# A change to a kernel

A Trainium2 kernel in Tile. Each change is traced through the code before it is run; then its result is given, and at the end why.

## The inputs

From the reference program:

~~~python
D_MODEL = 1024
BATCH = 1
SEQ = 1024
DEPTH = 1
GRID_W = 64
CTX_LEN = 256
D_SSD = D_MODEL
SSD_HEADDIM = 64
SSD_HEADS = D_SSD // SSD_HEADDIM
SSD_GROUPS = 4
SSD_HEADS_PER_GROUP = SSD_HEADS // SSD_GROUPS
SSD_STATE = 128
CONV_W = 5
CHUNK = 128
CONV_DIM = D_SSD + 2 * SSD_GROUPS * SSD_STATE
D_FOURIER = D_MODEL // 2
FOURIER_GROUPS = 4
FOURIER_CH = D_FOURIER // FOURIER_GROUPS
D_MIX = D_SSD + D_FOURIER
D_PROJ = D_SSD + CONV_DIM + 2 * SSD_HEADS + D_FOURIER
N_EXPERT_GROUPS = 4
EXPERTS_PER_GROUP = 8
N_EXPERTS = N_EXPERT_GROUPS * EXPERTS_PER_GROUP
TOP_K_INNER = 2
D_EXPERT = D_MODEL // 2
EXPERT_BLOCK = 128
EPS = 1e-6
kernel_name = 'hybrid_ssd_fourier_hmoe_dit_block'
_drawn_inputs = setup_inputs
def setup_inputs(seed: int = 0) -> dict:
    key = jax.random.key(seed)
    ks = jax.random.split(key, 26)
    f32 = jnp.float32
    def nrm(k, shape, scale):
        return jax.random.normal(k, shape, f32) * scale
    def gain(k, shape):
        return 1.0 + 0.05 * jax.random.normal(k, shape, f32)
    dt0 = jnp.exp(jax.random.uniform(ks[10], (DEPTH, 2, SSD_HEADS), f32,
                                     math.log(1e-3), math.log(1e-1)))
    dt_bias = dt0 + jnp.log(-jnp.expm1(-dt0))
    a_log = jnp.log(jax.random.uniform(ks[11], (DEPTH, 2, SSD_HEADS), f32, 1.0, 16.0))
    return {
        'x': nrm(ks[0], (BATCH, SEQ, D_MODEL), 1.0),
        'c': nrm(ks[1], (BATCH, D_MODEL), 1.0),
        'ctx': nrm(ks[2], (BATCH, CTX_LEN, D_MODEL), 1.0),
        'c_ctx': nrm(ks[3], (D_MODEL,), 1.0),
        'w_mod': nrm(ks[4], (DEPTH, D_MODEL, 6 * D_MODEL), D_MODEL ** -0.5),
        'b_mod': nrm(ks[5], (DEPTH, 6 * D_MODEL), 0.02),
        'norm1': gain(ks[6], (DEPTH, D_MODEL)),
        'w_in': nrm(ks[7], (DEPTH, D_MODEL, D_PROJ), D_MODEL ** -0.5),
        'conv_w': nrm(ks[8], (DEPTH, CONV_W, CONV_DIM), CONV_W ** -0.5),
        'conv_b': nrm(ks[9], (DEPTH, CONV_DIM), 0.02),
        'dt_bias': dt_bias,
        'a_log': a_log,
        'd_skip': gain(ks[12], (DEPTH, SSD_HEADS)),
        'ssd_norm': gain(ks[13], (DEPTH, D_SSD)),
        'w_four': nrm(ks[14], (DEPTH, FOURIER_GROUPS, FOURIER_CH, FOURIER_CH), FOURIER_CH ** -0.5),
        'w_out': nrm(ks[15], (DEPTH, D_MIX, D_MODEL), D_MIX ** -0.5),
        'norm2': gain(ks[16], (DEPTH, D_MODEL)),
        'w_rg': nrm(ks[17], (DEPTH, D_MODEL, N_EXPERT_GROUPS), D_MODEL ** -0.5),
        'b_rg': nrm(ks[18], (DEPTH, N_EXPERT_GROUPS), 0.01),
        'w_re': nrm(ks[19], (DEPTH, N_EXPERT_GROUPS, D_MODEL, EXPERTS_PER_GROUP), D_MODEL ** -0.5),
        'b_re': nrm(ks[20], (DEPTH, N_EXPERT_GROUPS, EXPERTS_PER_GROUP), 0.01),
        'w_eg': nrm(ks[21], (DEPTH, N_EXPERTS, D_MODEL, D_EXPERT), D_MODEL ** -0.5),
        'w_eu': nrm(ks[22], (DEPTH, N_EXPERTS, D_MODEL, D_EXPERT), D_MODEL ** -0.5),
        'w_ed': nrm(ks[23], (DEPTH, N_EXPERTS, D_EXPERT, D_MODEL), D_EXPERT ** -0.5),
        'final_norm': gain(ks[24], (D_MODEL,)),
    }
def setup_inputs(seed=0):
    import zlib
    import numpy as np
    out = dict(_drawn_inputs(seed))
    spreads = {}
    factors = {'d_skip': 5.047, 'b_rg': 3.161, 'b_re': 3.959}
    for name, (base, spread) in spreads.items():
        noise = np.random.default_rng([zlib.crc32(name.encode()), seed]).standard_normal(out[name].shape)
        drawn = base * np.exp(spread * noise) if base else spread * noise
        out[name] = jnp.asarray(drawn.astype(out[name].dtype))
    for name, factor in factors.items():
        out[name] = (out[name] * factor).astype(out[name].dtype)
    return out
~~~

## The kernel

This version passes the check below. Parts that the changes do not touch are left out, as marked.

~~~python
import itertools
from contextlib import ExitStack
import concourse.bass as bass
import concourse.tile as tile
from concourse import mybir
from concourse._compat import with_exitstack
F32 = mybir.dt.float32
F32R = mybir.dt.float32r
I32 = mybir.dt.int32
AF = mybir.ActivationFunctionType
ALU = mybir.AluOpType
AX = mybir.AxisListType
PSUM = bass.MemoryType.PSUM
DRAM = bass.MemoryType.DRAM
P = 128
D = 1024
KT = D // P
L = 1024
LC = 256
NQ = (L + LC) // P
NLAT = L // P
EPS = 1e-6
COL_XS, COL_B, COL_C, COL_DT, COL_F = 1024, 2048, 2560, 3072, 3104
NE = 32
K0 = 2
NFIX = 3
BIG = (3, 4, 5, 0, 6, 7, 1, 8, 2)
FEW = (2,) * 9
LAST = (9, 10, 11)
ROWS = [128] * 8 + [96] * 4 + [64] * 12 + [32] * 6 + [128] * K0
TWO = (64, 32)
NX = 20
NRAW = 12
NPRE = (10, 12)
AHEAD = 2
NSPL = 4
XBUFS = {"xe": 5, "ae": 5}
TINY = 1.0e-37
@with_exitstack
def block_kernel(ctx: ExitStack, tc: tile.TileContext, A):
    nc = tc.nc
    V, S, G, T = nc.vector, nc.scalar, nc.gpsimd, nc.tensor
    const = ctx.enter_context(tc.tile_pool(name="const", bufs=1))
    ps = ctx.enter_context(tc.tile_pool(name="ps", bufs=8, space=PSUM))
    dram = ctx.enter_context(tc.tile_pool(name="dram", bufs=1, space=DRAM))
    def bank(shape=(P, 512)):
        t = ps.tile([P, 512], F32, name="bank", tag="bank")
        return t[: shape[0], : shape[1]]
    def row_ap(ap, n, parts=P):
        return bass.AP(tensor=ap.tensor, offset=ap.offset, ap=[[0, parts], [1, n]])
# ... lines 51 to 54 left out
    rows = begin.enter_context(tc.tile_pool(name="rows", bufs=1, side="right"))
# ... lines 56 to 59 left out
    ident = identr.bitcast(F32)
# ... lines 61 to 68 left out
    for nm, n in (("norm1", 8), ("ssd_norm", 8), ("conv_b", 16), ("conv_w", 80), ("b_mod", 16)):
        src = A[nm]
# ... lines 71 to 73 left out
    cols = const.tile([P, 144], F32, name="cols")
# ... lines 75 to 95 left out
    ones = const.tile([P, P], F32, name="ones")
# ... lines 97 to 132 left out
    yb = dram.tile([2 * L, D], F32, name="yb")
    def load_w():
        if nload[0] == len(order):
            return
        col, n = order[nload[0]]
# ... lines 138 to 156 left out
    def proj(out, w, n, hhi, hlo, t0, t1, step=KT):
# ... lines 158 to 184 left out
    def weave(*parts):
        parts = [[iter(g), w, 0.0] for g, w in parts]
# ... lines 187 to 198 left out
    def mod_slices(slices):
# ... lines 200 to 209 left out
        def finish(s, acc):
            pt = bank((P, 4))
            for i in range(4):
                T.matmul(pt[:, i:i + 1], acc[:, i * P:(i + 1) * P], ones[:, 0:1], start=True, stop=True)
            cs = slice(4 * s, 4 * s + 4)
            V.tensor_add(mcols[:, cs], pt, bcols[:, cs])
            if s in (4, 5):
                V.scalar_tensor_tensor(mcols[:, cs], mcols[:, cs], 1.0, bcols[:, 4 * s + 16:4 * s + 20],
                                       op0=ALU.add, op1=ALU.mult)
# ... lines 219 to 277 left out
        pt = bank((P, len(qs) * P))
# ... lines 279 to 283 left out
        S.activation(dhi, pt, AF.Identity, bias=bmod[:, j, k:k + 1], scale=amod[:, j, k:k + 1])
# ... lines 285 to 331 left out
    for _ in mod_cols(1):
# ... lines 333 to 339 left out
        pt = bank()
# ... lines 341 to 352 left out
    def latent_h():
        for hf in range(2):
# ... lines 355 to 358 left out
            for k in range(KT):
                if hf == 0 and k == 4:
                    norm_in(6, NQ)
                ts = slice(hf * 512, (hf + 1) * 512)
# ... lines 363 to 367 left out
        pt = bank((P, LC))
# ... lines 369 to 391 left out
    def dt_path(dp):
# ... lines 393 to 403 left out
        W = NQ * 32
        pt = bank((P, W))
# ... lines 406 to 411 left out
        ex = dp.tile([P, W], F32, name="dt_e")
        S.activation(ex, v, AF.Abs)
        S.activation(ex, ex, AF.Exp, scale=-1.0)
# ... lines 415 to 427 left out
        V.scalar_tensor_tensor(acc, acc, 2.0, sr, op0=ALU.add, op1=ALU.mult)
# ... lines 429 to 434 left out
        cs, tot = bank((P, W)), bank((P, W))
# ... lines 436 to 466 left out
    def context_states(cw):
        prev = None
        def finish(g, pss):
            h0 = cw.tile([P, 2, 256], F32, name="h0c")
            for d in range(2):
                V.tensor_mul(hv(h0[:, d, :]), hv(pss[0][:, d * 256:(d + 1) * 256]),
                             hb(dec[:, d, 1 if d == 0 else 0, 4 * g:4 * g + 4]))
                V.tensor_add(h0[:, d, :], h0[:, d, :], pss[1][:, d * 256:(d + 1) * 256])
            nc.sync.dma_start(H0_d[:, g], h0)
# ... lines 476 to 492 left out
    def proj_group(g, st):
        st["xs"] = [ga.tile([P, L], F32, name=f"xsT{m}", bufs=2) for m in range(2)]
        st["C"] = ga.tile([P, L], F32, name="CT", bufs=2)
        todo = []
        for col, key in zip(group_cols(g), ("x0", "x1", "B", "C")):
# ... lines 498 to 600 left out
    def ssd_group(g, st):
# ... lines 602 to 620 left out
        def step(dst, src, d, c):
            pt = bank((P, 256))
            T.matmul(pt, tok[:, c, 256:384], xds.pop((d, c)), start=True, stop=True)
            V.tensor_mul(hv(dst), hv(src), hb(dec[:, d, c + 2, h4]))
            V.tensor_add(dst, dst, pt)
            return 0.43
# ... lines 627 to 659 left out
        def off(c):
            po = bank()
# ... lines 662 to 676 left out
        def gate(j, m):
            pt = bank()
            for i in range(4):
                T.transpose(pt[:, i * P:(i + 1) * P], tok[:, j * 4 + i, m * P:(m + 1) * P], ident)
            ts = slice(j * 512, (j + 1) * 512)
            yt = wk.tile([P, 512], F32, name="yt")
            V.scalar_tensor_tensor(yt, st["xs"][m][:, ts], dsk[:, 2 * g + m:2 * g + m + 1], pt, op0=ALU.mult,
                                   op1=ALU.add)
            V.tensor_mul(yt, yt, st["z"][m][:, ts])
            nc.sync.dma_start(gy_d[2 * g + m, :, ts], yt)
            return 0.43
        last = NLAT - 1
# ... lines 689 to 692 left out
        for i in range(last):
# ... lines 694 to 696 left out
            yield step(Hs[:, c - 1, :], hbwd(c), 1, c)
# ... lines 698 to 705 left out
        for c in range(NLAT):
            yield off(c)
            if c < last:
                if c + 1 < last:
                    scale_x(0, c + 1)
                yield step(Hs[:, c, :], hf[-1], 0, c)
                hf.append(Hs[:, c, :])
# ... lines 713 to 730 left out
    sts = [dict() for _ in range(4)]
# ... lines 732 to 735 left out
    ga = ga_ctx.enter_context(tc.tile_pool(name="ga", bufs=1, side="right"))
    dtc = ctx.enter_context(ExitStack())
    dp = dtc.enter_context(tc.tile_pool(name="dtp", bufs=1))
# ... lines 739 to 744 left out
    for g in range(4):
        nxt, w = [proj_z(g, sts[g])], 2
        if g < 3:
            nxt.append(proj_group(g + 1, sts[g + 1]))
# ... lines 749 to 756 left out
    late = ctx.enter_context(tc.tile_pool(name="late", bufs=1))
    g2row = late.tile([P, D], F32, name="g2row")
    NTAB = NE + NFIX + NX
    gate_t = late.tile([P, NTAB], F32, name="gate_t")
    tabs = late.tile([P, 2 * NE], F32, name="tabs")
    idx_t = late.tile([P, NTAB], I32, name="idx_t")
    idx_x = late.tile([P, NTAB], I32, name="idx_x")
    perm = late.tile([1, NE], I32, name="perm")
    first = late.tile([1, K0], I32, name="first")
    noe = late.tile([1, NX + 1], I32, name="noe")
    iot = late.tile([P, NE], F32, name="iot")
    nc.scalar.dma_start(iot, A["k_iota"])
    iotp = late.tile([P, P], F32, name="iotp")
    nc.scalar.dma_start(iotp, A["k_iotp"])
    sid = late.tile([P, 2, 2 * NLAT], F32, name="sid")
    nc.scalar.dma_start(sid, A["k_tok"])
    oh = late.tile([P, NLAT, 2, NE], F32, name="oh")
    posj = late.tile([P, NLAT, 2], F32, name="posj")
    gates = late.tile([P, NLAT, 2], F32, name="gates")
    base = late.tile([P, NLAT + 1, NE], F32, name="base")
    moe_ctx = ctx.enter_context(ExitStack())
    raw_pool = moe_ctx.enter_context(tc.tile_pool(name="raw", bufs=1))
    places_free = list(range(NRAW))
    def new_raw(shape, dt=F32):
        n = places_free.pop(0)
        return n, raw_pool.tile(shape, dt, name="e_raw", tag=f"e_raw{n}")
# ... lines 783 to 786 left out
    xb = dram.tile([L, D], F32, name="xb")
    hb2 = dram.tile([L, D], F32, name="hb2")
    wo = [new_raw([P, 2, 2, 512], F32R)[1] for _ in range(NRAW)]
    places_free.extend(range(NRAW))
    wo_raw = {}
    def load_wo(j, pool, tag, bufs, eng):
        n, k2 = j // 6, j % 6 * 2
        wo_raw[j] = pool.tile([P, 2, 512], F32, name="wo_raw", tag=tag, bufs=bufs)
        eng.dma_start(wo_raw[j], A["w_out"][0, k2 * P:(k2 + 2) * P, n * 512:(n + 1) * 512]
# ... lines 796 to 807 left out
    def tokens(g):
        edge, pab = specs.pop(g)
        ft = fo.tile([P, L], F32, name="ft", bufs=2)
        pa, pb, pn = bank(), bank(), bank((P, 1))
        for s, pt in enumerate((pa, pb)):
# ... lines 813 to 822 left out
        T.matmul(pn, edge[:, 0, :], ones[0:1, 0:1], start=False, stop=True)
# ... lines 824 to 831 left out
    mh, reds, rss, x1s, x1Ts, sq2s, parts, acc = {}, {}, {}, {}, {}, {}, {}, {}
    def split_mix(src, c, n, pool):
        mlo = pool.tile([P, n, P], F32R, name=f"mlo{n}")
        mx = mlo.bitcast(F32)
        nc.sync.dma_start(mx, src[:, :, c * P:(c + 1) * P].rearrange("k p t -> p k t"))
# ... lines 837 to 847 left out
    def prep_rs(c):
        pr = bank((P, 1))
        T.matmul(pr, reds.pop(c), ones[:, 0:1], start=True, stop=True)
        rss[c] = opl.tile([P, 1], F32, name="rs")
        rsqrt_mean(rss[c], pr, D, 4 * EPS, opl)
# ... lines 853 to 885 left out
    xgp = moe_ctx.enter_context(tc.tile_pool(name="xgp", bufs=1, side="right"))
    xgs = [xgp.tile([P, D], F32, name=f"xg{i}") for i in range(2)]
    op = phase2.enter_context(tc.tile_pool(name="op", bufs=1, side="right"))
    ow = phase2.enter_context(tc.tile_pool(name="ow", bufs=2, side="right"))
    wr = op.tile([P, KT, 36], F32, name="wr")
    nc.sync.dma_start(wr[:, :, 0:4], A["w_rg"][0].rearrange("(k p) g -> p k g", p=P))
    for g in range(4):
        nc.sync.dma_start(wr[:, :, 4 + 8 * g:12 + 8 * g], A["w_re"][0, g].rearrange("(k p) e -> p k e", p=P))
    br = op.tile([P, 36], F32, name="br")
    nc.sync.dma_start(br[:, 0:4], row_ap(A["b_rg"], 4))
    nc.sync.dma_start(br[:, 4:36], row_ap(A["b_re"], 32))
    def prep_four(c):
        split_mix(four_d, c, 4, ow)
        x1s[c] = ow.tile([P, D], F32, name="x1", bufs=3)
# ... lines 900 to 907 left out
    for j, nm in ((0, "g1row"), (2, "a2row"), (1, "s2row")):
        row[j] = op.tile([P, D], F32, name=nm)
        with tc.issue_after(last_load.ins):
            nc.sync.dma_start(row[j], mod_d[j:j + 1, :].to_broadcast([P, D]))
    g1row, s2row, a2row = row[0], row[1], row[2]
    mcol = mcols[:, 8:24]
    wra = op.tile([P, KT, 36], F32, name="wra")
    def router_weights():
        V.tensor_tensor(wra, wr, mcol[:, 8:16, None].to_broadcast([P, KT, 36]), op=ALU.mult)
        pt = bank((P, 36))
        for k in range(KT):
            T.matmul(pt, mcol[:, k:k + 1].to_broadcast([P, P]), wr[:, k, :], start=(k == 0), stop=(k == KT - 1))
        V.tensor_add(br, br, pt)
    strict = op.tile([P, P], F32, name="strict")
    V.tensor_sub(strict, tri[:, 0, :], ident)
    V.memset(base[:, 0, :], 0.0)
    for t in xgs:
        G.memset(t, 0.0)
    def mix_in(c, cs, t):
        V.tensor_mul(t, t, g1row[:, cs])
        V.tensor_add(x1s[c][:, cs], x1s[c][:, cs], t)
    MT = 0.65
    def product(units):
        for c, n, part in units:
            if (c, 8) in mh:
                parts[c] = mh.pop((c, 8)) + mh.pop((c, 4))
                sq2s[c] = ow.tile([P, 2], F32, name="sq2", bufs=3)
            ks = range(8, 12) if part else range(0, 8)
            pt = acc[n, part] = bank()
            if (c, n, part) == (NLAT - 1, 1, 1):
                t = ow.tile([P, 512], F32, name="mixt")
                V.tensor_scalar_mul(t, acc[n, 0], rss[c])
                mix_in(c, slice(n * 512, (n + 1) * 512), t)
            for k in ks:
                w = wo[6 * n + k // 2]
                T.matmul(pt, parts[c][k][0], w[:, 0, k % 2], start=(k == ks[0]), stop=False)
                T.matmul(pt, parts[c][k][0], w[:, 1, k % 2], start=False, stop=False)
                T.matmul(pt, parts[c][k][1], w[:, 0, k % 2], start=False, stop=(k == ks[-1]))
                yield MT
            if part:
                cs = slice(n * 512, (n + 1) * 512)
                t = ow.tile([P, 512], F32, name="mixt")
                if (c, n, part) == (NLAT - 1, 1, 1):
                    for i in range(2):
                        ci = slice(n * 512 + i * 256, n * 512 + (i + 1) * 256)
# ... lines 953 to 955 left out
                else:
                    S.activation(t, acc[n, 0], AF.Copy, scale=rss[c])
                    V.tensor_add(t, t, pt)
                    mix_in(c, cs, t)
                S.activation(t, x1s[c][:, cs], AF.Square, accum_out=sq2s[c][:, n:n + 1])
    def second_norm(c):
        ts = slice(c * P, (c + 1) * P)
        x1, sq2 = x1s[c], sq2s[c]
        nc.sync.dma_start(xb[ts, :], x1)
        V.tensor_add(sq2[:, 0:1], sq2[:, 0:1], sq2[:, 1:2])
        rsqrt_mean(sq2[:, 1:2], sq2[:, 0:1], D, EPS, ow)
    def second_mod(c):
        ts = slice(c * P, (c + 1) * P)
        x1, sq2 = x1s[c], sq2s[c]
        h2 = ow.tile([P, D], F32, name="h2", bufs=1)
        V.scalar_tensor_tensor(h2, x1, sq2[:, 1:2], a2row, op0=ALU.mult, op1=ALU.mult)
        h2p = ow.tile([P, D], F32, name="h2p", bufs=1)
        (V if c < NLAT - 1 else G).tensor_tensor(h2p.rearrange("t (k p) -> t p k", p=P),
                                                 h2.rearrange("t (p k) -> t p k", p=P),
                                                 s2row.rearrange("t (p k) -> t p k", p=P), op=ALU.add)
        nc.sync.dma_start(hb2[ts, :], h2p)
    def turn(c, halves=(0, 1)):
        if 0 in halves:
            x1Ts[c] = ow.tile([P, KT, P], F32, name="x1T")
        for j in halves:
            pt = bank()
            for i in range(4):
                k = j * 4 + i
                T.transpose(pt[:, i * P:(i + 1) * P], x1s[c][:, k * P:(k + 1) * P], ident)
            S.activation(x1Ts[c][:, j * 4:(j + 1) * 4, :].rearrange("p k t -> p (k t)"), pt, AF.Copy)
    lgp, lgs, boths, slotp = {}, {}, {}, {}
    def router(c, halves=(0, 1)):
        if 0 in halves:
            lgp[c] = bank((P, 36))
        pt = lgp[c]
        for j in halves:
            for k in range(4 * j, 4 * j + 4):
                T.matmul(pt, x1Ts[c][:, k, :], wra[:, k, :], start=(k == 0), stop=(k == KT - 1))
# ... lines 994 to 1007 left out
        V.tensor_reduce(m, vals, axis=AX.X, op=ALU.max)
        t = rt(n, name + "_t")
        V.tensor_tensor(t, vals, bc(m, n), op=ALU.is_lt)
        V.scalar_tensor_tensor(t, t, 64.0, io(n), op0=ALU.mult, op1=ALU.add)
        ix = rt(1, name + "_i")
        V.tensor_reduce(ix, t, axis=AX.X, op=ALU.min)
        return m, ix
    def token_rows(cs):
        V.tensor_scalar(idx_x[:, cs], idx_t[:, cs], 4 * L - 1 - L, None, op0=ALU.bitwise_and)
    def route(r):
        c0 = 2 * r
        lg = lgs.pop(r)
# ... lines 1020 to 1025 left out
        V.tensor_reduce(pg, eg, axis=AX.X, op=ALU.add)
        V.reciprocal(pg, pg)
        og = rt(4, "og")
        V.tensor_tensor(og, io(4), bc(ig, 4), op=ALU.is_equal)
# ... lines 1030 to 1038 left out
        V.tensor_tensor(o1, io(8), bc(i1, 8), op=ALU.is_equal)
# ... lines 1040 to 1044 left out
        V.tensor_tensor(o2, io(8), bc(i2, 8), op=ALU.is_equal)
        zs = rt(1, "zs")
        V.tensor_reduce(zs, es, axis=AX.X, op=ALU.add)
        V.reciprocal(zs, zs)
        V.tensor_tensor(es, es, bc(zs, 8), op=ALU.mult)
        pj = rt(2, "pj")
        st8 = rt(8, "st8")
        for j, o in enumerate((o1, o2)):
# ... lines 1053 to 1055 left out
        V.tensor_reduce(ps2, pj, axis=AX.X, op=ALU.add)
        V.reciprocal(ps2, ps2)
        V.tensor_tensor(ps2, ps2, pg, op=ALU.mult)
        V.tensor_tensor(gates[:, c0:c0 + 2, :], pj, bc(ps2, 2), op=ALU.mult)
        eid = rt(2, "eid")
        for j, ix in enumerate((i1, i2)):
            V.scalar_tensor_tensor(eid[:, :, j:j + 1], ig, 8.0, ix, op0=ALU.mult, op1=ALU.add)
        ohr = oh[:, c0:c0 + 2]
        for j in range(2):
            V.tensor_tensor(ohr[:, :, j, :], io(NE), bc(eid[:, :, j:j + 1], NE), op=ALU.is_equal)
# ... lines 1066 to 1068 left out
    def places(r):
        c0 = 2 * r
        ohr = oh[:, c0:c0 + 2]
        bothf = boths.pop(r).rearrange("p c e -> p (c e)")
        pp = bank((P, 4 * NE))
        T.matmul(pp[:, 0:2 * NE], strict, bothf, start=True, stop=True)
        T.matmul(pp[:, 2 * NE:], ones, bothf, start=True, stop=True)
# ... lines 1076 to 1088 left out
        for i in range(2):
            for j in range(2):
                V.tensor_scalar(ohs[:, i, j], iotp, posj[:, c0 + i, j:j + 1], None, op0=ALU.is_equal)
        slotp[r] = ohs, rv
    def tables_of(r):
        ohs, rv = slotp.pop(r)
# ... lines 1095 to 1103 left out
    w_g, w_u, w_d = A["w_eg"][0], A["w_eu"][0], A["w_ed"][0]
    def load_part(e, i):
        w = (w_g, w_u, w_d)[i // 2]
        w = w[e] if isinstance(e, int) else w[bass.ds(e, 1)].rearrange("o k n -> (o k) n")
        place, raw = new_raw([P, 4, 512])
        if i < 4:
            load = nc.sync.dma_start(raw, w.rearrange("(p k) n -> p k n", p=P)[:, i % 2 * 4:i % 2 * 4 + 4, :])
        else:
            load = nc.sync.dma_start(raw.rearrange("p (k j) n -> p k (j n)", j=2),
                                     w[i % 2 * 2 * P:(i % 2 + 1) * 2 * P, :].rearrange("(k p) n -> p k n", p=P))
        loads.append(load.ins)
        if len(loads) > AHEAD:
            tc.add_manual_dep(load.ins, loads[-1 - AHEAD].name,
                              mybir.DependencyInfo(mybir.DependencyClass.Sync, mybir.DependencyReason.DATA),
                              reason="loads in flight")
        return place, raw
    steps = [[NE - K0 + e] for e in range(K0)]
    groups = [list(range(K0))]
    few = iter(range(LAST[-1] + 1, NE - K0))
    for r, m in zip(BIG, FEW):
        groups.append(list(range(len(steps), len(steps) + 1 + m)))
        steps += [[r, NE + r] if r < NFIX else [r]] + [[next(few)] for _ in range(m)]
    groups.append(list(range(len(steps), len(steps) + len(LAST))))
    steps += [[r] for r in LAST]
    assert len(steps) == NE
    def units_of(group):
        if len(group) == 2:
            b, f = group
            return [(b, 0), (f, 0), (b, 1), (f, 1), (b, 2), (f, 2)]
        if group == groups[-1]:
            return [(st, u) for u in range(3) for st in group]
# ... lines 1135 to 1145 stand in the diff
                regs[st] = nc.values_load(perm[0:1, col:col + 1], engines=[mybir.EngineType.SP], min_val=0,
                                          max_val=NE - 1)
            weights[st, i] = load_part(regs.get(st, st), i)
    def done(st, i):
        if weights[st, i][0] is None:
            return
        places_free.append(weights[st, i][0])
        load_ahead()
    CW = 24 * MT
    N1 = NLAT - 2
    first_c = [(0, n, part) for part in range(2) for n in range(2)]
    mid_c = [[(c, n, part) for n in range(2) for part in range(2)] for c in range(1, N1)]
    last_c = [(c, n, part) for n in range(2) for c in (N1, N1 + 1) for part in range(2)]
    def end_tile(c):
        second_norm(c)
        if c < NLAT - 1:
            second_mod(c)
        if c + 2 < NLAT:
            prep_ssd(c + 2)
            prep_four(c + 2)
    tasks = []
    def at(t, f, *args):
        tasks.append((t, f, args))
    at(6.5 * MT, prep_rs, 0)
    at(15.5 * MT, router_weights)
    for c in range(N1):
        t = c * CW
        at(t + 20.5 * MT, prep_rs, c + 1)
        t += CW
        at(t + MT, end_tile, c)
        at(t + 8.0, turn, c)
        at(t + 10.5, router, c)
        if c % 2:
            at(t + 10.6, route, c // 2)
            at(t + CW + 8.0, places, c // 2)
            at(t + CW + 13.0, tables_of, c // 2)
    t = N1 * CW
    at(t + 2.0, prep_rs, N1 + 1)
    at(t + 1.5 * CW + MT, end_tile, N1)
    for c, h, dt in ((N1, 0, 0.5), (N1 + 1, 0, 1.0), (N1, 1, 1.5)):
        at(t + dt * CW + 5.0, turn, c, [h])
        at(t + dt * CW + 7.0, router, c, [h])
# ... lines 1188 to 1190 left out
    for dt in itertools.chain(*(product(u) for u in (first_c, *mid_c, last_c))):
        now += dt
        while tasks and tasks[0][0] <= now + 0.01:
            _, f, args = tasks.pop(0)
            f(*args)
    second_norm(NLAT - 1)
    for _, f, args in tasks:
        f(*args)
    nc.sync.dma_start(g2row, mod_d[3:4, :].to_broadcast([P, D]))
    load_ahead(K0, NPRE[0])
    turn(NLAT - 1, [1])
    router(NLAT - 1, [1])
    route(3)
    second_mod(NLAT - 1)
    load_ahead(K0, NPRE[1])
    places(3)
    tables_of(3)
    V.tensor_scalar(idx_t[:, NE - K0:NE], tabs[:, 0:K0], sid[:, 1, 0:1], None, op0=ALU.add)
    token_rows(slice(NE - K0, NE))
    V.tensor_copy(gate_t[:, NE - K0:NE], tabs[:, NE:NE + K0])
    phase2.close()
    mp = moe_ctx.enter_context(tc.tile_pool(name="moe", bufs=2))
    def tmp(shape, name, dt=F32):
        return mp.tile(shape, dt, name=name, bufs=1)
    def sums(row, name):
        t = tmp([P, 2, NE], name)
        V.tensor_copy(t[:, 0], row)
        for i, d in enumerate((1, 2, 4, 8, 16)):
# ... lines 1219 to 1222 left out
    def rows_of(col):
        return ROWS[col] if col < NE else P
    last_gather = [None]
    taken = itertools.count()
    def rows_at(src, idx, n, xg, last=L - 1):
        i = G.indirect_dma_start(out=xg[:n], out_offset=None, in_=src, bounds_check=last, oob_is_err=False,
                                 in_offset=bass.IndirectOffsetOnAxis(ap=idx[:n], axis=0))
        last_gather[0] = i.ins
        return xg[:n]
    def gather(col):
        return rows_at(hb2, idx_x[:, col:col + 1], rows_of(col), xgs[next(taken) % len(xgs)])
    def rank_experts():
        eye = ident[0:NE, 0:NE]
        key, t = tmp([NE, NE], "rk_k"), tmp([NE, NE], "rk_t")
        V.scalar_tensor_tensor(key, base[0:NE, NLAT, :], float(NE), iot[0:NE], op0=ALU.mult, op1=ALU.subtract)
# ... lines 1238 to 1240 left out
        V.tensor_reduce(kc, t, axis=AX.X, op=ALU.add)
        V.tensor_scalar(t, key, kc, None, op0=ALU.is_gt)
        V.tensor_reduce(rc, t, axis=AX.X, op=ALU.add)
        pm = tmp([NE, NE], "rk_p")
        V.tensor_scalar(pm, iot[0:NE], rc, None, op0=ALU.is_equal)
        pc = tmp([NE, 1], "rk_pc")
        V.tensor_scalar_add(pc, sid[0:NE, 1, 0:1], -2.0 * L)
        pt = bank((NE, 2 * P))
        for i in range(2):
            T.transpose(pt[:, i * P:(i + 1) * P], tabs[:, i * NE:(i + 1) * NE], ident)
# ... lines 1251 to 1258 left out
        V.tensor_scalar(idx_t[:, 0:n], pp[:, 0:n], sid[:, 1, 0:1], None, op0=ALU.add)
        token_rows(slice(0, n))
# ... lines 1261 to 1263 left out
        for v, g in itertools.groupby([2 * P] * NFIX + ROWS[NFIX:]):
# ... lines 1265 to 1269 left out
        V.tensor_reduce(cc, cap, axis=AX.X, op=ALU.add)
        return rc, cc
    def more_tables(rc, cc):
        t = tmp
        NO = NFIX + NX
        pr = bank((P, 2 * NE))
        for i, c in enumerate((rc, cc)):
            T.matmul(pr[:, i * NE:(i + 1) * NE], c.to_broadcast([NE, P]), ident[0:NE, 0:NE], start=True, stop=True)
# ... lines 1278 to 1281 left out
        V.tensor_sub(ov, base[:, NLAT, :], rk[:, 1])
        V.tensor_scalar_add(ovi, ov, 127.0)
        V.tensor_scalar(ovi, ovi, 7, None, op0=ALU.arith_shift_right)
# ... lines 1285 to 1289 left out
        cmp, oc, pj = t([NX, NE], "cmp"), t([NX, 1], "oc"), t([NX, 1], "opj")
        V.tensor_scalar_add(pj, sid[0:NX, 1, 0:1], -2.0 * L)
        V.tensor_scalar(cmp, ob[0:NX], pj, None, op0=ALU.is_le)
        V.scalar_tensor_tensor(cmp, inc[0:NX], pj, cmp, op0=ALU.is_gt, op1=ALU.mult)
        V.tensor_mul(cmp, cmp, iot[0:NX])
        V.tensor_reduce(oc, cmp, axis=AX.X, op=ALU.add)
        yield
        po = bank((1, NX))
        T.matmul(po, oc, ident[0:NX, 0:NX], start=True, stop=True)
        oef = t([1, NX + 1], "oef")
        V.tensor_copy(oef[:, 0:NX], po)
        V.tensor_copy(oef[:, NX:], inc[0:1, NE - 1:NE])
        V.tensor_copy(noe, oef)
        yield
        N2 = NLAT * 2
# ... lines 1305 to 1307 left out
        for i, row in enumerate((rk[:, 0], rk[:, 1], ob)):
# ... lines 1309 to 1311 left out
            xs3.append(x)
# ... lines 1313 to 1317 left out
        V.tensor_scalar(bi, bi, 7, None, op0=ALU.arith_shift_right)
        V.tensor_copy(bf, bi)
        slot = t([P, N2], "ovsl")
        V.scalar_tensor_tensor(slot, bf, -128.0, xc, op0=ALU.mult, op1=ALU.add)
        xq, g2 = t([P, N2], "ovxq"), t([P, N2], "ovg2")
        V.scalar_tensor_tensor(xq, xo, NFIX + 1.0, bf, op0=ALU.add, op1=ALU.add)
        V.scalar_tensor_tensor(xq, bf, 0.0, xq, op0=ALU.is_ge, op1=ALU.mult)
        V.tensor_scalar(g2, xr, float(NFIX), None, op0=ALU.is_lt)
        V.scalar_tensor_tensor(g2, bf, -1.0, g2, op0=ALU.is_equal, op1=ALU.mult)
        V.scalar_tensor_tensor(g2, xr, 1.0, g2, op0=ALU.add, op1=ALU.mult)
# ... lines 1328 to 1333 left out
        for m in range(0, N2, 4):
            px = bank((P, 2 * NO))
            for n in range(m, m + 4):
                ohx = mp.tile([P, NO], F32, name="ohx")
                V.tensor_scalar(ohx, iot[:, 0:NO], xq[:, n:n + 1], None, op0=ALU.is_equal)
                ohs = mp.tile([P, P], F32, name="ohs")
                V.tensor_scalar(ohs, iotp, slot[:, n:n + 1], None, op0=ALU.is_equal)
                rv = mp.tile([P, 2, NO], F32, name="rv")
# ... lines 1342 to 1349 left out
        V.tensor_scalar(idx_t[:, NE:], acc[:, 0:NO], sid[:, 1, 0:1], None, op0=ALU.add)
        token_rows(slice(NE, NTAB))
        V.tensor_copy(gate_t[:, NE:], acc[:, NO:])
    def split(raw, k):
        hi = mp.tile([P, 2, 512], F32R, name="e_hi", bufs=NSPL)
        lo = mp.tile([P, 2, 512], F32R, name="e_lo", bufs=NSPL)
        w = raw[:, k:k + 2, :]
        S.activation(hi, w, AF.Copy)
        V.tensor_tensor(lo, w, hi.bitcast(F32), op=ALU.subtract)
        return hi, lo
    def kind_of(cols):
        return "three" if len(cols) > 1 else "two" if rows_of(cols[0]) in TWO else "one"
    def turned(src, kind, name, kt, whole=None):
        n = src.shape[0]
        def new(part, m, dt):
            t = mp.tile([P, kt, P], dt, name=name + part, tag=name, bufs=XBUFS[name])
            return t.rearrange("p k t -> p (k t)")[:, 0:kt * m].rearrange("p (k t) -> p k t", t=m)
        if kind == "one":
            whole = new("w", n, F32) if whole is None else whole
        elif kind == "two":
            whole = new("b", 2 * n, F32R)
            hi, lo = whole[:, :, 0:n], whole[:, :, n:2 * n]
        else:
            hi, lo = new("h", n, F32R), new("l", n, F32R)
        for j in range(0, kt, 4):
            pt = bank((P, 4 * n))
            for i in range(4):
                T.transpose(pt[:, i * n:(i + 1) * n], src[:, (j + i) * P:(j + i + 1) * P], ident[:n, :n])
            pt = pt.rearrange("p (k t) -> p k t", t=n)
            if kind == "one":
                S.activation(whole[:, j:j + 4, :], pt, AF.Copy)
            else:
                S.activation(hi[:, j:j + 4, :], pt, AF.Copy)
                V.tensor_sub(lo[:, j:j + 4, :], pt, hi[:, j:j + 4, :].bitcast(F32))
        return (whole,) if kind == "one" else (hi, lo, whole)
    def mm(out, kind, x, k, w, i, first, last):
        if kind == "one":
# ... lines 1387 to 1400 left out
    def rows_bank(kind, x):
        return bank(((x[2] if kind == "two" else x[0]).shape[2], 512))
    def folded(pt, t):
        n = t.shape[0]
        if pt.shape[0] == n:
            return pt
        S.activation(t, pt[n:2 * n], AF.Copy)
        V.tensor_add(t, t, pt[0:n])
        return t
    def half_up(kind, xs, st, i0, mid):
        pts = [rows_bank(kind, x) for x in xs]
        for k2 in range(0, KT, 2):
            part = i0 + k2 // 4
            raw = weights[st, part][1]
            w = raw[:, k2 % 4:k2 % 4 + 2, :] if kind == "one" else split(raw, k2 % 4)
            for x, pt in zip(xs, pts):
                for i in range(2):
                    mm(pt, kind, x, k2 + i, w, i, k2 + i == 0, k2 + i == KT - 1)
            if k2 % 4:
                done(st, part)
            if k2 == 4:
# ... lines 1422 to 1429 stand in the diff
        for k in range(4):
            raw = weights[st, 4 + k // 2][1]
            w = raw[:, k % 2 * 2:k % 2 * 2 + 2, :] if kind == "one" else split(raw, k % 2 * 2)
            for n in range(2):
                for a, pt in zip(as_, pts[n]):
                    mm(pt, kind, a, k, w, n, k == 0, k == 3)
            if k % 2:
                done(st, 4 + k // 2)
            if k == 1:
                mid()
        for n in range(2):
            ns = slice(n * 512, (n + 1) * 512)
            for col, y, pt in zip(cols, ys, pts[n]):
                m = rows_of(col)
                V.scalar_tensor_tensor(y[:, ns], folded(pt, y[:, ns]), gate_t[:m, col:col + 1], g2row[:m, ns],
                                       op0=ALU.mult, op1=ALU.mult)
        return list(zip(cols, ys))
    def put_rows(dst, idx, col, y, last):
        return G.indirect_dma_start(
            out=dst, out_offset=bass.IndirectOffsetOnAxis(ap=idx[:rows_of(col), col:col + 1], axis=0), in_=y,
            in_offset=None, bounds_check=last, oob_is_err=False)
    def keep_rows(col, y):
        put_rows(yb, idx_t, col, y, 2 * L - 1)
    def up_gate(pg, n):
        t = mp.tile([P, 512], F32, name="e_t", bufs=5)[:n]
        S.activation(t, folded(pg, t), AF.Silu)
        return t
    def up_prod(t, pu):
        n = t.shape[0]
        a = mp.tile([P, 512], F32, name="e_a", tag="e_t", bufs=5)[:n]
        V.tensor_mul(a, t, folded(pu, a))
        return a
    class Expert:
        def __init__(self, st, cols):
            self.st, self.cols, self.kind = st, cols, kind_of(cols)
        def fetch(self):
            self.rows = [gather(c) for c in self.cols]
        def turn_x(self):
            self.xs = [turned(x, self.kind, "xe", KT) for x in self.rows]
        def turn_a(self):
            self.ats = [turned(a, self.kind, "ae", 4) for a in self.as_]
        def unit(self, u, mid):
            if u == 0:
                pg = half_up(self.kind, self.xs, self.st, 0, mid)
                self.ts = [up_gate(p, rows_of(c)) for p, c in zip(pg, self.cols)]
            elif u == 1:
                pu = half_up(self.kind, self.xs, self.st, 2, mid)
# ... lines 1477 to 1483 stand in the diff
    for st in groups[0]:
        experts[st].fetch()
    xgs.append(mp.tile([P, D], F32, name="xg", bufs=1))
    V.memset(xgs[-1], 0.0)
    for e in range(K0):
        with tc.issue_after(last_gather[0]):
            G.memset(first[:, e:e + 1], e)
        regs[e] = nc.values_load(first[:, e:e + 1], engines=[mybir.EngineType.SP], min_val=0, max_val=NE - 1)
    load_ahead(K0)
    tables = more_tables(*rank_experts())
    load_ahead()
    for st in groups[0]:
        experts[st].turn_x()
    def run_group(n, group, then, beside):
        late = []
        held = 0
        for st in then:
            held += len(steps[st])
            if held <= len(xgs):
                experts[st].fetch()
            else:
                late.append(experts[st].fetch)
        units = units_of(group)
        at_mid = {}
        for st in group:
            u = units.index((st, 1)) + 1
            at_mid.setdefault(u, []).append(experts[st].turn_a)
        for i, st in enumerate(then):
            at_mid.setdefault(max(len(units) - len(group) + i - 1, 0), []).extend([experts[st].turn_x, *late])
            late = []
        for i, (st, u) in enumerate(units):
            def mid():
                for f in [*at_mid.get(i, []), *beside.get((i, 0), [])]:
                    f()
            experts[st].unit(u, mid)
            for f in beside.get((i, 1), []):
                f()
            if n or i > 2:
                next(tables, None)
    for n, group in enumerate(groups[:-1]):
        then = groups[n + 1]
        if any(len(steps[st]) > 1 for st in then):
            for _ in tables:
# ... lines 1527 to 1574 stand in the diff
        sq2 = mp.tile([P, 3], F32, name="fsq", bufs=3)[:n]
        S.activation(o, x, AF.Square, accum_out=sq2[:, 0:1])
        yield
# ... lines 1578 to 1647 stand in the diff
    t = {}
    t["k_ident"] = np.eye(P, dtype=np.float32)
    le = (i[:, None] <= i[None, :])
    t["k_tri"] = np.stack([le, le.T], 1).astype(np.float32)
    t["k_sel4"] = np.tile(np.eye(2, dtype=np.float32), (2, 1))
    t["k_mask"] = (np.stack([~le, ~le.T], 1) * np.float32(-1e30)).astype(np.float32)
    n = np.arange(P)
    ang = 2 * np.pi * (n[:, None] * n[None, :] % P) / P
    t["k_dft"] = (np.stack([np.cos(ang), np.sin(ang)], 1) / np.sqrt(L * P)).astype(np.float32)
    n = np.arange(256)
    tab = np.zeros((4, 2, P, 256))
    for q, (f, odd) in enumerate(((np.cos, 0), (np.cos, 1), (np.sin, 0), (np.sin, 1))):
        tab[q] = f((2 * np.pi / L) * (n[:, None] * (2 * n[None, :] + odd) % L)).reshape(2, P, 256)
    t["k_tab"] = np.ascontiguousarray(tab.transpose(2, 0, 1, 3)).astype(np.float32)
    t["k_alt"] = np.where(n % 2 == 0, 1.0, -1.0).astype(np.float32)[None]
    t["k_iota"] = np.tile(np.arange(NE, dtype=np.float32), (P, 1))
    t["k_iotp"] = np.tile(np.arange(P, dtype=np.float32), (P, 1))
    p = np.arange(P, dtype=np.float32)[:, None]
    tok = np.zeros((P, 2, 2 * NLAT), np.float32)
    tok[:, 0] = np.arange(2 * NLAT) // 2 * P + p + np.arange(2 * NLAT) % 2 * L - 2 * L
    tok[:, 1] = 2 * L + p
    t["k_tok"] = tok
    t["k_zero"] = np.zeros((1, D), np.float32)
    return t
_INS = ["x", "c", "ctx", "c_ctx", "w_mod", "b_mod", "norm1", "w_in", "conv_w", "conv_b", "dt_bias", "a_log",
        "d_skip", "ssd_norm", "w_four", "w_out", "norm2", "w_rg", "b_rg", "w_re", "b_re", "w_eg", "w_eu", "w_ed",
        "final_norm"]
def kernel(**inputs):
    import numpy as np
    import concourse.bacc as bacc
    from concourse.bass_utils import run_bass_kernel_spmd
    nc = bacc.Bacc("TRN2", target_bir_lowering=False, num_devices=1)
    arrays = {n: np.ascontiguousarray(inputs[n]) for n in _INS}
    arrays.update(_tables())
    A = {}
    feed = {}
    for n, a in arrays.items():
        feed[f"in_{n}"] = a
        A[n] = nc.dram_tensor(f"in_{n}", a.shape, mybir.dt.from_np(a.dtype), kind="ExternalInput").ap()
    A["out"] = nc.dram_tensor("out_0", (1, L, D), F32, kind="ExternalOutput").ap()
    with tile.TileContext(nc) as tc:
        block_kernel(tc, A)
    r = run_bass_kernel_spmd(nc, [feed], core_ids=[0])
    return r.results[0]["out_0"]
~~~

## The check

Each version is built for the chip and then run in the instruction-level simulator with its race detector on. The run must end, and the outputs must be finite and agree with the reference within bounds. A version can fail by a data race, a semaphore race, a deadlock, NaN or inf, wrong values, a read of memory that it has not written, or a refusal by the build. The simulator fills memory that was never written with NaN and refuses most reads of bytes that still belong to an earlier tile. Tile gives a tile its slot at its first write; tiles of one tag take their slots in the order in which the code first writes them, while other ready work may be reordered; a deadlock over slots is found when the kernel is built. The race detector takes semaphore waits and drains, with what follows from them, as order. Queue order serves between TensorE's matmuls and transposes, except in the row-tile case below; on another engine it does not order a compute instruction's write after an earlier compute instruction's read, whatever the distance. It also counts as data races, when nothing orders them, two engines on one PSUM bank and 32-partition quadrant, reads included; two matmuls from different row tiles of one tiling mode into one bank and quadrant; and two Pool instructions in which different Q7 cores both read or both write the same 16 partitions, the cores being counted from each operand's start partition. A wait on an engine's compute instruction covers its earlier compute instructions. Most reads of SBUF or PSUM bytes last written under another tensor's name are refused, padding included.

## Change 1, to the kernel above

~~~diff
--- before.py
+++ after.py
@@ -1135,11 +1135,19 @@
         b, f, f2 = group
         return [(b, 0), (f, 0), (f, 1), (b, 1), (f2, 0), (f2, 1), (b, 2), (f, 2), (f2, 2)]
     seq = [(st, 2 * u + i) for g in groups for st, u in units_of(g) for i in range(2)]
+    end = seq[-6:]
+    seq[-6:] = [("fin", 0), ("fin", 1), ("fin", 2), ("fin", 3), end[0], ("fin", 4), end[1], ("fin", 5), end[2],
+                ("fin", 6), end[3], ("fin", 7), end[4], end[5]]
     weights, regs = {}, {}
     def load_ahead(upto=NE, n=None):
         for j in range(len(weights), n or len(seq)):
             st, i = seq[j]
-            if st >= upto or not places_free:
+            if not places_free:
+                break
+            if st == "fin":
+                weights[st, i] = fin_load(i)
+                continue
+            if st >= upto:
                 break
             if st >= K0 and st not in regs:
                 col = steps[st][0]
@@ -1422,8 +1430,9 @@
                 mid()
         return pts
     def down(kind, cols, as_, st, mid):
-        if st == NE - 1:
-            ys = [mp.tile([P, D], F32, name="e_yl", tag="e_lo", bufs=NSPL)[:rows_of(col)] for col in cols]
+        if st >= NE - 1:
+            ys = [(more_y if st >= NE else mp.tile([P, D], F32, name="e_yl", tag="e_lo", bufs=NSPL))[:rows_of(col)]
+                  for col in cols]
         else:
             ys = [mp.tile([P, D], F32, name="e_y", bufs=2)[:rows_of(col)] for col in cols]
         pts = [[rows_bank(kind, a) for a in as_] for _ in range(2)]
@@ -1477,7 +1486,7 @@
                 self.as_ = [up_prod(t, p) for t, p in zip(self.ts, pu)]
             else:
                 self.ys = down(self.kind, self.cols, self.ats, self.st, mid)
-                if self.st != NE - 1:
+                if self.st not in groups[-1]:
                     for col, y in self.ys:
                         keep_rows(col, y)
     experts = [Expert(st, cols) for st, cols in enumerate(steps)]
@@ -1527,48 +1536,21 @@
                 pass
         run_group(n, group, then, {})
     n_more = nc.values_load(noe[0:1, NX:NX + 1], min_val=0, max_val=NX)
-    class Halves:
-        def __init__(self, e, i):
-            w = (w_g, w_u, w_d)[i // 2][bass.ds(e, 1)].rearrange("o k n -> (o k) n")
-            self.parts = []
-            for j in range(2):
-                t = mp.tile([P, 2, 512], F32, name="e_half", tag="e_hi", bufs=NSPL)
-                if i < 4:
-                    k = i % 2 * 4 + 2 * j
-                    nc.sync.dma_start(t, w.rearrange("(p k) n -> p k n", p=P)[:, k:k + 2, :])
-                else:
-                    k = i % 2 * 2 + j
-                    nc.sync.dma_start(t.rearrange("p k n -> p (k n)"), w[k * P:(k + 1) * P, :])
-                self.parts.append(t)
-        def __getitem__(self, at):
-            return self.parts[at[1].start // 2][:, 0:2, :]
-    def more(j):
-        with tc.If(n_more > j):
-            e = nc.values_load(noe[0:1, j:j + 1], min_val=0, max_val=NE - 1)
-            more_expert = Expert(NE + j, [NE + NFIX + j])
-            more_expert.fetch()
-            more_expert.xs = [turned(more_expert.rows[0], "one", "xe", KT, more_x)]
-            for u in range(3):
-                weights.update({(NE + j, i): (None, Halves(e, i)) for i in (2 * u, 2 * u + 1)})
-                if u == 2:
-                    more_expert.ats = [turned(more_expert.as_[0], "one", "ae", 4, more_a)]
-                more_expert.unit(u, lambda: None)
-                for i in (2 * u, 2 * u + 1):
-                    weights.pop((NE + j, i))
-            if j + 1 < NX:
-                more(j + 1)
-    more_x = mp.tile([P, KT, P], F32, name="more_x", tag="xe", bufs=XBUFS["xe"])
-    more_a = mp.tile([P, 4, P], F32, name="more_a", tag="ae", bufs=XBUFS["ae"])
-    more(0)
     out = A["out"][0]
-    fin_rows, stores = {}, []
-    fn = mp.tile([P, D], F32, name="fn", tag="e_lo", bufs=NSPL)
+    stores = []
+    fn = mp.tile([P, D], F32, name="fn", tag="xe", bufs=XBUFS["xe"])
+    nc.sync.dma_start(fn, row_ap(A["final_norm"], D))
     def fin_load(c):
-        ts = slice(c * P, (c + 1) * P)
-        fin_rows[c] = [mp.tile([P, D], F32, name=f"fin{i}", tag=t, bufs=b)
-                       for i, (t, b) in enumerate((("xe", XBUFS["xe"]), ("e_hi", NSPL), ("e_lo", NSPL)))]
-        for t, src in zip(fin_rows[c], (xb, yb[0:L], yb[L:2 * L])):
-            nc.sync.dma_start(t, src[ts])
+        place, ys = new_raw([P, 2, D])
+        x = mp.tile([P, D], F32, name="fin_x", tag=("e_hi", "e_lo")[c % 2], bufs=NSPL)
+        nc.sync.dma_start(x, xb[c * P:(c + 1) * P])
+        nc.sync.dma_start(ys, yb.rearrange("(j t) d -> t j d", j=2)[c * P:(c + 1) * P])
+        return place, ys, x
+    def after_stores(p):
+        for st in stores:
+            tc.add_manual_dep(p.ins, st.ins.name,
+                              mybir.DependencyInfo(mybir.DependencyClass.Sync, mybir.DependencyReason.DATA),
+                              reason="rows written before")
     def norm_steps(x, o, n, put, *more_rows):
         for y in more_rows:
             V.tensor_add(x, x, y)
@@ -1578,70 +1560,127 @@
         V.tensor_scalar(sq2[:, 1:2], sq2[:, 0:1], 1.0 / D, EPS, op0=ALU.mult, op1=ALU.add)
         G.tensor_tensor(sq2[:, 2:3], sq2[:, 1:2], neg_half[:n, 0:1], op=ALU.pow)
         yield
-        V.scalar_tensor_tensor(o, x, sq2[:, 2:3], fn[:n], op0=ALU.mult, op1=ALU.mult)
-        put(o)
+        V.scalar_tensor_tensor(x, x, sq2[:, 2:3], fn[:n], op0=ALU.mult, op1=ALU.mult)
+        put(x)
         yield
+    def token_tile(c, ordered=False):
+        place, ys, x = weights["fin", c]
+        def put(x):
+            p = nc.scalar.dma_start(out[c * P:(c + 1) * P, :], x)
+            if ordered:
+                after_stores(p)
+            stores.append(p)
+        yield from norm_steps(x, ys[:, 0], P, put, ys[:, 0], ys[:, 1])
     running = {}
-    def tick(i):
-        if i < NLAT:
-            x, y, y2 = fin_rows.pop(i)
-            def put(o):
-                stores.append(nc.scalar.dma_start(out[i * P:(i + 1) * P, :], o))
-            running[i] = norm_steps(x, y, P, put, y, y2)
-            next(running[i])
-            if i + 2 < NLAT:
-                fin_load(i + 2)
-        for c in (i - 1, i - 2):
-            if c in running:
-                next(running[c])
+    def step(*cs):
+        for c in cs:
+            if c not in running:
+                running[c] = token_tile(c) if c < NLAT else last_rows(c - NLAT)
+            next(running[c])
+            if c < NLAT and weights["fin", c][0] is not None:
+                places_free.append(weights["fin", c][0])
+                weights["fin", c] = (None, *weights["fin", c][1:])
+                load_ahead()
     e_last = [experts[st] for st in groups[-1]]
     idx_o = late.tile([P, len(LAST)], I32, name="idx_o")
+    idx_f = late.tile([P, 2, len(LAST)], F32, name="idx_f")
+    same = mp.tile([P, len(LAST), P], F32, name="same", tag="xe", bufs=XBUFS["xe"])
+    xgs_of = [(0, 1), (2, 1), (0, 1)]
     sums_of = {}
+    def pairs():
+        for i, e in enumerate(e_last):
+            col = e.cols[0]
+            V.tensor_scalar(idx_o[:, i:i + 1], idx_t[:, col:col + 1], L, None, op0=ALU.bitwise_xor)
+            V.tensor_copy(idx_f[:, 0, i:i + 1], idx_t[:, col:col + 1])
+            V.tensor_copy(idx_f[:, 1, i:i + 1], idx_o[:, i:i + 1])
+        for j in (1, 2):
+            dg = mp.tile([P, P], F32, name="dg", tag="e_t", bufs=5)
+            V.tensor_scalar_mul(dg, ident, idx_f[:, 1, j:j + 1])
+            po = bank((P, P))
+            T.matmul(po, ones, dg, start=True, stop=True)
+            for i in range(j):
+                V.tensor_scalar(same[:, i + j - 1], po, idx_f[:, 0, i:i + 1], None, op0=ALU.is_equal)
     def others(i):
         col = e_last[i].cols[0]
         n = rows_of(col)
-        V.tensor_scalar(idx_o[:, i:i + 1], idx_t[:, col:col + 1], L, None, op0=ALU.bitwise_xor)
-        sums_of[i] = [rows_at(xb, idx_x[:, col:col + 1], n, xgs[i % 2 * 2]),
-                      rows_at(yb, idx_o[:, i:i + 1], n, xgs[1], 2 * L - 1)]
+        k, k2 = xgs_of[i]
+        sums_of[i] = [rows_at(xb, idx_x[:, col:col + 1], n, xgs[k]),
+                      rows_at(yb, idx_o[:, i:i + 1], n, xgs[k2], 2 * L - 1)]
     def sum_others(i):
         x, y = sums_of[i]
         V.tensor_add(x, x, y)
-    def finish(i):
+    def shared(j):
+        n = rows_of(e_last[j].cols[0])
+        pts = []
+        for h in range(2):
+            pt = bank((n, 512))
+            for i in range(j):
+                col, y = e_last[i].ys[0]
+                m = rows_of(col)
+                T.matmul(pt, same[:m, i + j - 1, :n], y[:, h * 512:(h + 1) * 512], start=i == 0, stop=i == j - 1)
+            pts.append(pt)
+        return pts
+    def add_shared(j, pts):
+        x = e_last[j].ys[0][1] if j == 2 else sums_of[j][0]
+        for h, pt in enumerate(pts):
+            hs = slice(h * 512, (h + 1) * 512)
+            V.tensor_add(x[:, hs], x[:, hs], pt)
+    def last_rows(i):
         col, y = e_last[i].ys[0]
         n = rows_of(col)
         def put(o):
             p = put_rows(out, idx_x, col, o, L - 1)
-            for st in stores:
-                tc.add_manual_dep(p.ins, st.ins.name,
-                                  mybir.DependencyInfo(mybir.DependencyClass.Sync, mybir.DependencyReason.DATA),
-                                  reason="rows written before")
+            after_stores(p)
             stores[:] = [p]
         o = mp.tile([P, D], F32, name="fin_o", tag="e_hi", bufs=NSPL)[:n]
-        running[NLAT + i] = norm_steps(sums_of[i][0], o, n, put, y)
-        next(running[NLAT + i])
-    def first_loads():
-        nc.sync.dma_start(fn, row_ap(A["final_norm"], D))
-        fin_load(0)
-        fin_load(1)
+        yield from norm_steps(sums_of[i][0], o, n, put, y)
     def go(f, *args):
         return lambda: f(*args)
-    def on(i):
-        return lambda: next(running[NLAT + i])
-    beside = {(1, 1): [first_loads], (2, 1): [go(tick, 0)], (3, 0): [go(tick, 1)], (3, 1): [go(tick, 2)],
-              (4, 0): [go(tick, 3)], (4, 1): [go(tick, 4), go(others, 0)], (5, 0): [go(tick, 5)],
-              (5, 1): [go(sum_others, 0)], (6, 0): [go(tick, 6)], (6, 1): [go(tick, 7)],
-              (7, 0): [go(tick, 8), go(others, 1)], (7, 1): [go(tick, 9), go(finish, 0)],
-              (8, 0): [go(sum_others, 1), on(0), go(finish, 1)]}
+    kept = {}
+    def share(j):
+        kept[j] = shared(j)
+    beside = {(0, 1): [pairs], (1, 0): [go(step, 0)], (1, 1): [go(step, 0, 1)], (2, 0): [go(step, 0, 1, 2)],
+              (2, 1): [go(step, 1, 2, 3), go(others, 0)], (3, 0): [go(step, 2, 3)], (3, 1): [go(step, 3, 4)],
+              (4, 0): [go(sum_others, 0), go(others, 1), go(step, 4, 5)], (4, 1): [go(step, 4, 5)],
+              (5, 0): [go(step, 5, 6)], (5, 1): [go(step, 6, 7), go(sum_others, 1)], (6, 0): [go(step, 6, 7)],
+              (6, 1): [go(step, 7, NLAT)], (7, 0): [go(share, 1), go(step, NLAT)],
+              (7, 1): [lambda: add_shared(1, kept[1]), go(step, NLAT, NLAT + 1), go(others, 2)],
+              (8, 0): [go(step, NLAT + 1)]}
     with tc.manual_schedule():
         run_group(len(groups), groups[-1], [], beside)
-        on(0)()
-        on(1)()
-        others(2)
-        on(1)()
+        add_shared(2, shared(2))
+        step(NLAT + 1)
+    more_x = mp.tile([P, KT, P], F32, name="more_x", tag="xe", bufs=XBUFS["xe"])
+    more_a = mp.tile([P, 4, P], F32, name="more_a", tag="ae", bufs=XBUFS["ae"])
+    more_y = mp.tile([P, D], F32, name="more_y", tag="e_lo", bufs=NSPL)
+    def more(j):
+        with tc.If(n_more > j):
+            e = nc.values_load(noe[0:1, j:j + 1], min_val=0, max_val=NE - 1)
+            weights.update({(NE + j, i): load_part(e, i) for i in range(6)})
+            more_expert = Expert(NE + j, [NE + NFIX + j])
+            more_expert.fetch()
+            more_expert.xs = [turned(more_expert.rows[0], "one", "xe", KT, more_x)]
+            for u in range(3):
+                if u == 2:
+                    more_expert.ats = [turned(more_expert.as_[0], "one", "ae", 4, more_a)]
+                more_expert.unit(u, lambda: None)
+            if j + 1 < NX:
+                more(j + 1)
+            if j == 0:
+                others(2)
+                for ex in e_last[:2]:
+                    keep_rows(*ex.ys[0])
+                for c in range(NLAT):
+                    weights["fin", c] = fin_load(c)
+                    for _ in token_tile(c, True):
+                        pass
+                    places_free.append(weights["fin", c][0])
+    more(0)
+    with tc.manual_schedule():
         sum_others(2)
-        finish(2)
-        on(2)()
-        on(2)()
+        step(NLAT + 2)
+        step(NLAT + 2)
+        step(NLAT + 2)
 def _tables():
     import numpy as np
     i = np.arange(P)
~~~

### Trace

1. The hunks, in order.
 - `seq`: eight `("fin", c)` entries are woven into the last six loads. `load_ahead` sends them to `fin_load`.
 - `down`: steps from NE on write `more_y`.
 - `unit`: no step of the last group calls `keep_rows` any longer.
 - Removed: `Halves` and the early `more(0)`.
 - `fin_load` uses an `e_raw` place [P,2,D] and an `e_hi` or `e_lo` slot; `fn` moves to tag `xe`.
 - `norm_steps` writes its result into `x`.
 - `pairs`, `same` (tag `xe`), `dg` (tag `e_t`), `idx_f`, `shared` and `add_shared` are new. They use `idx_t`, `idx_o` and PSUM banks.
 - `more(0)` runs after the last group with `load_part`, and then rewrites all of `out`. The rows of step 31 are put last.

2. Is `fin_load` called before Python defines it? Twelve places exist, so loads made equal parts done plus 12. The last group's parts before the woven tail are u = 0 and 1 of steps 29, 30, 31, twelve in all. When the earlier groups are finished, loading stands exactly before `("fin", 0)`. The definition follows that loop, and the `fin` test precedes `st >= upto`, so no string meets an integer comparison.

3. Is each `fin` tile loaded before its first step?
 - Unit 0 frees two places: fin0, fin1.
 - Unit 1's first part frees one for fin2. `step(0)` at (1,0) finds fin0 and frees one for fin3. The second part loads end0.
 - (1,1): tile 1 frees a place, fin4. Unit 2 loads end1, (2,0) fin5, then end2; (2,1) fin6.
 - Unit 3 loads end3 and fin7, and `step(4)` at (3,1) loads end4. Tile 4 is present there.
 - A later freed place takes end5, needed only in unit 8.
 Tile 7 starts at (5,1), after its load.

4. Can a place be reused too soon? `places_free.append` runs after the first `next`, whose last use of `ys` is `S.activation(o, x, AF.Square, ...)` with `o` equal to `ys[:, 0]`. The final multiply is now `V.scalar_tensor_tensor(x, x, ...)`, outside `ys`. The next raw tile of that tag follows all those accesses in code, and Tile waits for them.

5. Slots. `e_hi` gets fin0, 2, 4, 6, then `fin_o`; `e_lo` gets fin1, 3, 5, 7, then `e_yl`, then `more_y`. The last group's 96-row experts are kind "one", so no `split` competes. `e_yl` waits for tile 1, whose store was issued at (2,1), far earlier. `xe` holds three last-group xs, `fn` and `same`: five of five. `more_x` comes later, when the xs are finished. In `e_t`, both `dg` tiles end at their matmuls. `e_y` has two slots, for steps 29 and 30, and nothing claims that tag afterwards. `fsq` has three; at (2,0) tile 0 makes its last step before tile 2 allocates. No slot cycle appears.

6. What does `same` hold? `po = ones.T @ dg` gives every partition the value `idx_o_j[t]`. Comparing it with `idx_f[:, 0, i]` gives 1 where slot k of expert i carries the other choice of slot t of j. Indices i + j - 1 are 0, 1, 2, so all three planes are written before use. An empty slot is 2L+p, and its xor is 3L+p; neither collides with a token. These values are small integers, held exactly in fp32. `T.matmul(pt, same[:m, ...], y[...])` has K = 96 and a 96x512 output within one bank, legal for both operands. `add_shared` reads one PSUM input per VectorE instruction.

7. Are contributions missing now that 29 and 30 are not put into `yb`? Expert 30's shared rows get y29 from `shared(1)`. Expert 31's get y29 and y30 added into y31. A token shared by 29 and 30 is first written incomplete by `last_rows(0)`, then complete by `last_rows(1)`; `stores[:] = [p]` and `after_stores` order them. The first put waits for all eight tile stores, the last of which is issued at (6,1), in the list before `step(NLAT)`.

8. Does reading `yb` rows never put give NaN? The passing code loads finals at (1,1) and later, before the last group's `keep_rows`, so those reads already found unput rows. A `k_zero` table exists, but its use is in left-out lines. As the previous version passed with the same reads of rows not yet put, zero contents are what the printed lines imply; the actual fill is not visible.

9. Buffers of `others`. (2,1): xgs[0], xgs[1]. (4,0): `sum_others(0)` precedes `others(1)`, which takes xgs[2], xgs[1]. (7,1): `add_shared(1)`, then `step(NLAT, NLAT+1)` puts xgs[0], then `others(2)` refills 0 and 1. The write follows the scatter's read in code and Tile tracks that WAR. `idx_o` was written by `pairs` at (0,1). Gathers that skip rows leave earlier finite data, and puts skip those rows.

10. The overflow path. All twelve places are free, and six are popped per expert; `done` returns them. Its `load_ahead` has an empty range, since `weights` holds at least `len(seq)` keys. `more_expert.fetch` spoils the xgs, but `others(2)` runs again inside the If. It precedes `keep_rows` of 29 and 30, so nothing is counted twice beside y31's added part. Then the eight tiles are reloaded from the completed `yb` and stored with `after_stores`. Expert 31's rows there lack a term but are overwritten by the final put.

11. Do manual dependencies across the If matter? `load_part` and `token_tile(c, True)` add Sync edges from inside the If to instructions outside, and the final put depends on stores inside it. Tile schedules an If as one unit, so these edges fall on that unit in code order, forward only. With the branch not taken, `stores` still contains the put of `last_rows(1)`. How the builder lowers a wait on a skipped store is not printed; data dependencies already cross the same If through `yb` and xgs.

12. PSUM order. `share(1)` takes two banks in the middle of unit 7, drained by `add_shared` right after it; with two for `down` that is four of eight. Every bank is a separate tile, and the Trainium skill's PSUM page makes same-bank access by two engines the hazard; Tile's tracking serializes that. SBUF grows only by the tiny `idx_f`.

13. Weighing. No certain fault was found. The riskiest access is the set of `out` writes, which overlap: tile stores, row puts, stores inside the If, and the last put. `after_stores(p)` closes each pair, with the If crossing as the remaining doubt (data race or hang). The unseen fill of `yb` ranks second. The forecast is that the version passes.

Verdict before the run: it passes the check (chance of passing: 70 in 100).

### Result

The version deadlocked.

~~~text
DeadlockException: Deadlock detected!
Tile more_y_12342 (needed by I-12343, BassTileConditionalBlock from kernel.py::1657) is waiting for a slot of tag 'e_lo' of pool 'moe' (bufs=4); only 1 of that tag's slots is held (by e_yl_12312), but this control-flow block can't start until as many are free as its body uses.
If the tiles on a line above must be live at the same time, raise bufs= for their tag or give some of them another tag.
  line 1727, in kernel: with tile.TileContext(nc) as tc:
~~~

## Trying a fix

The block at the message's end is `tc.If(n_more > j)`. Its `e_lo` need is more than the one `more_y_12342` it names: that tile is first written by `down` in the body, and the reload loop calls `fin_load`, whose odd `c` (1, 3, 5, 7) take `fin_x` from `e_lo`. Five tiles over `bufs=4` want all four slots at once. `e_yl_12312`, the `y` of expert 31, holds one until `step(NLAT + 2)` after the block, so three at most can be free. The fault is set off by the change's `weights["fin", c] = fin_load(c)` inside the If. A repair can keep the body's `e_lo` use at three or fewer. The reloads can all use `e_hi`, which nothing holds there; extra `e_lo` buffers would cost SBUF, and both `e_y` slots hold rows needed inside.

~~~diff
--- before.py
+++ after.py
@@ -1541,7 +1541,7 @@
     fn = mp.tile([P, D], F32, name="fn", tag="xe", bufs=XBUFS["xe"])
     nc.sync.dma_start(fn, row_ap(A["final_norm"], D))
-    def fin_load(c):
+    def fin_load(c, tag=None):
         place, ys = new_raw([P, 2, D])
-        x = mp.tile([P, D], F32, name="fin_x", tag=("e_hi", "e_lo")[c % 2], bufs=NSPL)
+        x = mp.tile([P, D], F32, name="fin_x", tag=tag or ("e_hi", "e_lo")[c % 2], bufs=NSPL)
         nc.sync.dma_start(x, xb[c * P:(c + 1) * P])
         nc.sync.dma_start(ys, yb.rearrange("(j t) d -> t j d", j=2)[c * P:(c + 1) * P])
@@ -1672,5 +1672,5 @@
                     keep_rows(*ex.ys[0])
                 for c in range(NLAT):
-                    weights["fin", c] = fin_load(c)
+                    weights["fin", c] = fin_load(c, "e_hi")
                     for _ in token_tile(c, True):
                         pass
~~~

The body now asks `e_lo` for `more_y` alone, with three slots free. Its eight `fin_x` turn over four `e_hi` slots; the earlier `fin_x` and both `fin_o` have ended, and the third `fin_o` comes after the block. `xe` needs one slot beside `fn`, `ae` one, and `fsq` and the raw places are free. No SBUF is added. What remains is the ordering of `out` and the load edges across the If, which this build had not yet shown to work. Chance of passing: 77 in 100.

The patched version passed the check.

The run confirms that `e_lo` demand inside the block was the fault, and that the crossing waits pass the check. It does not show whether the overflow branch was taken, and the patched version was not run on a chip. The patch cures the fault for the check. Within the block it gives up `e_lo` for the odd `fin_x`, so all eight reloads share the four `e_hi` slots. The reload itself and the woven loads stay.

## Why change 1 failed

The deciding rule comes from the build's message: a control-flow block needs its slots free before it starts, so turnover inside it cannot supply them. Before the change, `more(0)` stood ahead of the last group. The tile of step 31 was then first written after the block, and the final loads on `e_lo` also came after it, so neither was held across it nor part of its demand.

On a chip. The build stops while the instructions are being ordered, so no program exists and nothing reaches a chip.

The trace in hindsight. Step 5 is where it went wrong: "`e_lo` gets fin1, 3, 5, 7, then `e_yl`, then `more_y`" and "No slot cycle appears". Of the final loads, it counted the woven ones only. Step 10 then said "the eight tiles are reloaded" without asking which tag they take.

Step 11 stated that an If is scheduled as one unit but applied this only to manual dependencies, not to slots. The closing `step(NLAT + 2)` after `more(0)` showed a tile live across the block. Setting that beside `bufs=NSPL` and the body's own tiles of the tag would have exposed the shortage.

Step 13 accordingly named the `out` writes and the fill of `yb` as the risks, left slots out and forecast a pass. The patched version keeps both of those, and its run reported neither.

To carry over. When a change adds first writes of tiles to a `tc.If` body, or makes tiles live across the block, count per tag the tiles that the body uses (up to `bufs`) against the slots left by tiles that are written before the block and still used after it but not in it.
